# A change to a kernel

A Trainium2 kernel in Tile. Each change is traced through the code before it is run; then its result is given, and at the end why.

## The inputs

From the reference program:

~~~python
D_MODEL = 1024
BATCH = 1
SEQ = 512
DEPTH = 2
D_BRANCH = 512
M_HEADS = 4
M_HEAD_DIM = D_BRANCH // M_HEADS
M_CHUNK = 64
M_CONV = 4
R_BLOCKS = 8
R_BLOCK_DIM = D_BRANCH // R_BLOCKS
R_CONV = 4
R_C = 8.0
A_HEADS = 8
A_HEAD_DIM = D_BRANCH // A_HEADS
IDX_HEADS = 8
IDX_DIM = 64
TOPK_MAX = 256
Q_BLOCK = 128
ROPE_THETA = 10000.0
D_FF = 3 * D_MODEL
FFN_CONV = 3
EPS = 1e-6
IN_SPLITS = (
    2 * D_BRANCH,
    D_BRANCH,
    D_BRANCH,
    M_HEADS,
    M_HEADS,
    D_BRANCH,
    D_BRANCH,
    D_BRANCH,
    D_BRANCH,
    D_BRANCH,
    IDX_HEADS * IDX_DIM,
    IDX_DIM,
    IDX_HEADS,
    3 * D_MODEL,
)
N_IN = sum(IN_SPLITS)
CHUNK = 64
D_RWKV = D_MODEL // 2
HEAD_SIZE = 64
N_HEADS = D_RWKV // HEAD_SIZE
D_DECAY_LORA = max(32, int(round(1.8 * D_MODEL ** 0.5 / 32)) * 32)
D_AAA_LORA = max(32, int(round(1.8 * D_MODEL ** 0.5 / 32)) * 32)
D_MV_LORA = max(32, int(round(0.7 * D_MODEL ** 0.5 / 32)) * 32)
D_POOL = D_MODEL // 2
N_MOD = 6 * D_MODEL
def setup_inputs(seed=0):
    out = dict(first_inputs(seed))
    for name, value in second_inputs(seed + 1).items():
        if name != "x":
            out[name + "_2"] = value
    return out
def setup_inputs(seed=0):
    import zlib
    import numpy as np
    out = dict(_drawn_inputs(seed))
    spreads = {}
    factors = {'mlstm_conv_b': 5.5,
     'mlstm_i_bias': 64.0,
     'mlstm_norm': 5.305,
     'rglru_b_a': 44.713,
     'rglru_b_x': 23.775,
     'ffn_conv_b': 3.239,
     'norm_final': 2.729,
     'v_down_2': 2.987,
     'mu_v_2': 7.021,
     'w_up_2': 8.0,
     'a0_2': 8.0,
     'v0_2': 64.0,
     'v_up_2': 2.956,
     'k_k_2': 15.22,
     'k_a_2': 4.192,
     'lnx_g_2': 10.987,
     'lnx_b_2': 60.595,
     'pool_scale_2': 9.388,
     'norm_ffn': 4.118,
     'norm2_g_2': 3.491}
    for name, (base, spread) in spreads.items():
        noise = np.random.default_rng([zlib.crc32(name.encode()), seed]).standard_normal(out[name].shape)
        drawn = base * np.exp(spread * noise) if base else spread * noise
        out[name] = __import__('jax').numpy.asarray(drawn.astype(out[name].dtype))
    for name, factor in factors.items():
        out[name] = (out[name] * factor).astype(out[name].dtype)
    return out
~~~

## The kernel

This version passes the check below. Parts that the changes do not touch are left out, as marked.

~~~python
from contextlib import ExitStack, contextmanager
import ml_dtypes
import numpy as np
import concourse.bass as bass
import concourse.tile as tile
from concourse import mybir
from concourse._compat import with_exitstack
F32 = mybir.dt.float32
BF16 = mybir.dt.bfloat16
F32R = mybir.dt.float32r
I32 = mybir.dt.int32
ACTF = mybir.ActivationFunctionType
# ... lines 13 to 61 left out
UNITS = weight_units()
UIDX = {(k, g): i for i, (k, g, _, _) in enumerate(UNITS)}
VEC = {}
def _vec_plan():
# ... lines 66 to 70 left out
    for l in range(DEPTH):
# ... lines 72 to 74 left out
        for k, w in (("adab", 48), ("n1", 8), ("mu", 15), ("w0", 4), ("a0", 4), ("v0", 4), ("kk", 4), ("ka", 4),
                     ("rk", 4), ("lg", 4), ("lb", 4), ("ps", 4), ("n2", 8)):
# ... lines 77 to 98 left out
NC1 = _cst_plan(1, (("cmask", 128), ("dmask", 128), ("inv", 1), ("sgn", 1)))
NC2 = _cst_plan(2, (("bones", 128), ("hsel", 2), ("invc", 64)))
NC3 = _cst_plan(3, (("mA", 128), ("cs", 512)))
def consts():
# ... lines 103 to 116 left out
    inv = (10000.0 ** (-np.arange(0, 64, 2) / 64)).astype(np.float32)
    put("inv", inv[i % 32][:, None])
# ... lines 119 to 129 left out
def pack(inp):
# ... lines 131 to 150 left out
    for l in range(DEPTH):
# ... lines 152 to 235 left out
        pv(("n2", l), inp["norm2_g_2"][l])
# ... lines 237 to 264 left out
def kernel_body(ctx: ExitStack, tc: tile.TileContext, aps: dict, out: bass.AP, taps=None, stop=None,
                           start=None):
    nc = tc.nc
    V, A, G, T = nc.vector, nc.scalar, nc.gpsimd, nc.tensor
    taps = taps or {}
    cp = ctx.enter_context(tc.tile_pool(name="cp", bufs=1))
    wp = ctx.enter_context(tc.tile_pool(name="wp", bufs=2))
# ... lines 272 to 275 left out
    def phase(sb, ps):
        with ExitStack() as e:
# ... lines 278 to 289 left out
    def SM(name, n, bufs=4):
        return sp.tile([128, n], F32, name=name, tag=name, bufs=bufs)
    def MX(name, tag="lin", banks=1):
        return cur[tag][0].tile([128, banks * 512], F32, name=name, tag="p" + tag)
# ... lines 294 to 332 left out
    def split(src, nm, tag, scale=1.0, ltag=None):
        H = U(nm + "H", tag, dt=F32R)
        L = U(nm + "L", ltag or tag, dt=F32R)
        if isinstance(scale, float) and scale == 1.0:
            A.copy(H, src)
# ... lines 338 to 341 left out
        parted[:] = [i.ins]
        return H, L
    def wunit(key, g, tag=None, sub=None):
        sub = sub or V.tensor_tensor
        i = UIDX[key, g]
        _, _, kt, n = UNITS[i]
        w = kt * n
        raw = wp.tile([128, UNIT], F32, name="raw", tag="raw", bufs=3)
        if tag:
            hl = [[U("w" + p, tag, dt=F32R) for _ in range(2)] for p in "hl"]
        else:
            hl = [[wp.tile([128, UNIT // 2], F32R, name="w" + p, tag="w" + p, bufs=5) for _ in range(2)] for p in "hl"]
# ... lines 354 to 356 left out
        with tc.high_priority(offset=300):
            for j, (h, l) in enumerate(cut):
                sl = slice(j * q, (j + 1) * q)
                A.copy(h[:, :q], raw[:, sl])
# ... lines 361 to 368 left out
    later = []
    def run_later(n=None):
        if n and later:
            later[0][0] -= n
        while later and (n is None or later[0][0] <= 0):
            later.pop(0)[1]()
    newest = []
    def behind():
        return tc.issue_after(newest[0])
# ... lines 378 to 384 left out
    def lin_fm(*a, **k):
        for _ in lin_steps(*a, **k):
            pass
    def lin_steps(key, mts, hs, evac, first=0, last=0, tag="lin", fine=0):
# ... lines 389 to 395 left out
        def part(m, ps, sl, k):
# ... lines 397 to 399 left out
            newest[:] = [mm.ins]
            run_later(2 if sl is ALL else 1)
        if first:
            ps = [MX("lnt", t) for t in {"T2": ("T2",) * 3,
# ... lines 404 to 417 left out
        for m in range(first, mts - last):
# ... lines 419 to 421 left out
            ps = MX("lnt", t, 2)[:, :512] if t == "a2" else MX("lnt", t)
# ... lines 423 to 432 left out
        for sl in HALVES if last else ():
            for m in range(mts - last, mts):
                ps = MX("lnt", tag)
# ... lines 436 to 439 left out
    def lin_tokens(key, l, hs, evac):
        units = []
        ps = [MX("lnt", t) for t in ("pb", "pb", "lin", "lin")]
# ... lines 443 to 446 left out
        for a in (0, 2):
            for k in range(KD):
                wh, wl = units[k // 2](k % 2, ALL)
                for t in (a, a + 1):
                    o = slice(t * 128, t * 128 + 128)
                    with tc.issue_after(newest[0]) if newest and a == 0 else ExitStack():
# ... lines 453 to 458 left out
    def tm_steps(key, hs, evac, first=0, fine=0):
        pts = []
        def ev(m, ps):
            t = U("vT", "v")
            A.copy(t, ps)
            pts.append(t)
        yield from lin_steps(key, 4, hs, ev, first=first, fine=fine)
        for t in range(4):
            pt = MX("vt")
# ... lines 468 to 471 left out
    def rsqrt(v, n, nm, bufs=4):
        y = SM(nm + "y", n, bufs)
        t = SM(nm + "t", n, bufs)
        V.tensor_scalar(y.bitcast(I32), v.bitcast(I32), -0.5, float(0x5F3759DF), op0=ALU.mult, op1=ALU.add)
        for _ in range(3):
            V.tensor_mul(t, y, y)
            V.scalar_tensor_tensor(t, t, -0.5, v, op0=ALU.mult, op1=ALU.mult)
            V.scalar_tensor_tensor(y, t, 1.5, y, op0=ALU.add, op1=ALU.mult)
        return y
# ... lines 481 to 491 left out
    def bcast(r, dst, sl):
# ... lines 493 to 495 left out
        R = MX("R", first_of("pb", "ch", "nm"))
        T.matmul(R[:, sl], C("ones"), dg, start=True, stop=True)
        A.copy(dst[:, sl], R[:, sl])
    def rms_finish(sl, twice=False):
        ms = MX("ms", first_of("pb", "ch", "nm"))
        with behind() if newest else ExitStack():
# ... lines 502 to 504 left out
        newest[:] = [mm.ins]
# ... lines 506 to 511 left out
        r = rsqrt(v, n, "rms")
# ... lines 513 to 519 left out
    def normed(g, shift=None):
        hs = [(U("hH", "h", dt=F32R), U("hL", "h", dt=F32R)) for _ in range(KD)]
        def half(sl):
            for k in range(KD):
# ... lines 524 to 526 left out
                if shift is None:
                    A.copy(H, h)
                    if k in (1, 3, 5):
                        G.tensor_tensor(L, h, H.bitcast(F32), op=ALU.subtract)
                    else:
                        given[:] = [V.tensor_sub(L, h, H.bitcast(F32)).ins]
# ... lines 533 to 539 left out
    def norm_halves(name, l):
# ... lines 541 to 551 left out
        def one():
            later.extend([[D1, lambda: next(st[0])], [D2, spread]])
        def other():
            run_later()
            later.extend([[d3, lambda: next(st[1])], [d4, spread2]])
# ... lines 557 to 569 left out
    def taps_conv(ps, taps_w, bias, nt, tag="v"):
        y = U("cv", tag)
        A.activation(y, ps, ACTF.Identity, bias=bias, scale=taps_w[nt - 1])
# ... lines 573 to 582 left out
    def together(*gens):
        for _ in both(*gens):
            pass
    def lent(gen, n):
        for _ in range(n):
            if next(gen, gen) is gen:
                return
            yield
    def merge(*a, **k):
        for _ in merge_steps(*a, **k):
            pass
    def merge_steps(key_g, key_b, l, hs, ys, merged, tag, ytag, fine=0, done=None, bank="lin"):
        yhl = [split(y, "y", ytag, sc) for y, sc in ys]
        gt = []
        def evg(m, ps):
            t = U("gt", tag)
            A.activation(t, ps, ACTF.Tanh, scale=0.5)
            gt.append(t)
        def evb(m, ps):
# ... lines 602 to 605 left out
            else:
# ... lines 607 to 609 left out
                if done and m:
                    with tc.issue_after(i.ins):
                        done(m - 1)
        sg, sb = lin_steps((key_g, l), 8, hs, evg, tag=bank, fine=fine), lin_steps((key_b, l), 8, yhl, evb, tag=bank, fine=fine)
        for _ in range(8):
# ... lines 615 to 620 left out
    def rope_tables():
# ... lines 622 to 624 left out
        nc.sync.dma_start(pi32, bass.AP(tensor=aps["pos"].tensor, offset=aps["pos"].offset, ap=[[0, 128], [1, S]]))
        ang = U("ang", "t")
        V.tensor_copy(ang, pi32)
        V.tensor_scalar(ang, ang, C("inv"), None, op0=ALU.mult)
# ... lines 629 to 653 left out
    def rope(q, n, o, ps=None):
# ... lines 655 to 662 left out
    def rope_ev(lst, nm, tag):
        def ev(m, ps):
            q = U("rq", "t")
            A.copy(q, ps)
            o = U("ro", "t")
            i = rope(q, 128, o, ps)
            with tc.issue_after(i.ins):
# ... lines 670 to 675 left out
    def dsa_mask(j, qi, kid, wcol, masks):
        wd = 128 * (j + 1)
        acc = U("sc", "sc")
        for h in range(8):
            e, p = h % 2, h // 2
            ps = MX("is", "pb")
# ... lines 682 to 700 left out
    def dsa_attend(j, q, k, v, mk, yc):
        wd = 128 * (j + 1)
        pv = MX("pv", "pv")
        lgs, pts = {}, {}
        def logits(p):
            (qh, ql), (kh, kl) = q[p], k[p]
            at = MX("at", "a2", 2)
# ... lines 708 to 725 left out
        def transposed(h):
            tp = MX("tp", "pb")
# ... lines 728 to 730 left out
            A.copy(pts[h][:, :wd], tp[:, :wd])
# ... lines 732 to 750 left out
        for p in range(4):
            A.copy(yc[p][:, j * 128:j * 128 + 128], pv[:, p * 128:p * 128 + 128])
# ... lines 753 to 757 left out
    def mgates(smt, l, out):
# ... lines 759 to 765 left out
        A.activation(af[r], smt[rf], ACTF.Abs, bias=ifb[rf], scale=1.0)
        A.activation(af[r], af[r], ACTF.Exp, scale=-1.0)
        yield
        A.activation(af[r], af[r], ACTF.Ln, bias=1.0)
        ls = U("ls", "rl")
        V.tensor_scalar(ls[r], smt[rf], ifb[rf], 0.0, op0=ALU.add, op1=ALU.min)
        yield
        V.tensor_scalar(T1[r], smt[r], ifb[r], None, op0=ALU.add)
# ... lines 774 to 781 left out
        V.tensor_tensor_scan(m[r], ls[r], T1[r], 0.0, op0=ALU.add, op1=ALU.max)
# ... lines 783 to 786 left out
        A.activation(T1[rf], m[r], ACTF.Exp, scale=-1.0)
        yield
        Gt = [U("GtH", "t", dt=F32R), U("GtL", "fd", dt=F32R)]
        A.copy(Gt[0][r], ls[r])
# ... lines 791 to 794 left out
    def mlstm(T1, Gt, q, k, v, mo, ya):
        r = slice(64, 68)
        tp = MX("tc", "pb")
# ... lines 798 to 800 left out
        A.copy(col, tp.rearrange("p (t c) -> p t c", t=4)[:, :, 64:100])
        rest = iter(())
        for h in range(4):
            gb = MX("gb", "pb")
# ... lines 805 to 807 left out
            A.copy(gs, gb)
# ... lines 809 to 812 left out
            for i in range(4):
# ... lines 814 to 817 left out
                sp_ = MX("sp", "pb")
# ... lines 819 to 827 left out
            for j in range(4):
                o = MX("o", "pb")
                for i in range(j + 1):
                    T.matmul(o[:, :129], P[i][:, j * 128:j * 128 + 128], v[i][:, h, :], start=(i == 0), stop=(i == j))
                A.copy(num[:, j, :], o[:, :129])
# ... lines 833 to 844 left out
            rs = rsqrt(vv, 4, "mrs")
            V.tensor_mul(rd, rd, rs)
            yield
            def give(h, num, mv, rd):
# ... lines 849 to 851 left out
                for _ in range(3):
                    yield
                yt = MX("yt", "pb")
# ... lines 855 to 859 left out
        for _ in rest:
            yield
        yield
    def rglru(l, xc, gl):
# ... lines 864 to 869 left out
        A.activation(t0, t0, ACTF.Exp, scale=-1.0)
        A.activation(t0, t0, ACTF.Ln, bias=1.0)
        V.tensor_scalar(spl, lam, -1.0, 0.0, op0=ALU.mult, op1=ALU.max)
        V.tensor_add(spl, spl, t0)
        V.tensor_scalar(spl, spl, 2.0, None, op0=ALU.mult)
# ... lines 875 to 884 left out
        for i in range(4):
            tr.append(U("tr", "t"))
            ti = U("ti", "t")
            for nm, t, c in (("wa", tr[i], i), ("wx", ti, 4 + i)):
                ps = MX("rps", "pb")
                T.matmul(ps, wax[nm][:, i * 128:i * 128 + 128], xc[i], start=True, stop=True)
                A.activation(t, ps, ACTF.Tanh, bias=hb[:, c:c + 1], scale=0.5)
            dec.append(U("dec", "fm"))
            A.activation(dec[i], tr[i], ACTF.Exp, bias=ns[:, i:i + 1], scale=ns[:, i:i + 1])
            A.activation(tr[i], tr[i], ACTF.Tanh, bias=spl[:, i:i + 1], scale=spl[:, i:i + 1])
# ... lines 895 to 903 left out
    def ffn(l, hs, chunks, names, glu, upd, nxt):
        gs = [{} for _ in chunks]
        def beside_ada(m, ps):
            i = upd(m, ps)
            if ada_todo:
                ada_part(i.ins)
# ... lines 910 to 930 left out
    def add1(m, ps, sl=ALL):
        return V.tensor_add(x[m][:, sl], x[m][:, sl], ps[:, sl])
    def finishing(mts, upd, name, l):
        one, other = norm_halves(name, l)
        def f(m, ps, sl=ALL):
            i = upd(m, ps, sl)
            settled[:] = [i.ins]
            with tc.issue_after(i.ins):
# ... lines 939 to 944 left out
    def mix1(l):
# ... lines 946 to 949 left out
        tap(f"h{l}", [h for h, _ in hs])
        v = []
        def ev_v(t, ps):
            vt = U("v", "fd")
            A.copy(vt, ps)
# ... lines 955 to 959 left out
        lin_fm(("sm", l), 1, hs, lambda m, ps: A.copy(smt, ps))
        wcol = SM("wcol", 48, 1).rearrange("p (t c) -> p t c", t=4)
        def columns():
            tp = MX("wt")
            for t in range(4):
                T.transpose(tp[:, t * 128:t * 128 + 128], smt[:, t * 128:t * 128 + 128], ident)
            A.copy(wcol, tp.rearrange("p (t c) -> p t c", t=4)[:, :, 64:76])
# ... lines 967 to 973 left out
        def ev_qi(m, ps):
            rq = U("rq", "t")
            A.copy(rq, ps)
            roped.append(U("qo", "t"))
            i = rope(rq, 128, roped[m], ps)
            if m:
                with tc.issue_after(i.ins):
# ... lines 981 to 984 left out
        def heads(m):
            o = roped[m]
            qi.append([])
            for e in range(2):
                t = U("qe", "fm", dt=F32R)
                high, low = slice(64 * e, 64 * e + 64), slice(64 - 64 * e, 128 - 64 * e)
                A.copy(t[high], o[high])
                V.tensor_sub(t[low], o[high], t[high].bitcast(F32))
                qi[m].append(t)
        def chosen(pace):
            n = 0
            for _ in range(4):
                yield
            for j in (1, 2, 3):
                for _ in dsa_mask(j, qi, kid, wcol, masks):
# ... lines 1000 to 1010 left out
        fill = chosen((50, 60, 60))
        together(keys(), lent(fill, 60))
        yc = [U("yc", "fd") for _ in range(4)]
        cw, cb = VC("cw", l), VC("cb", l)
        qk, mv, mo = [], [], []
        def ev_qk(m, ps):
            y = taps_conv(ps, [cw[:, t * 8 + m:t * 8 + m + 1] for t in range(4)], cb[:, m:m + 1], 4)
            s = x[m]
            A.activation(s, y, ACTF.Tanh, scale=0.5)
            V.scalar_tensor_tensor(s, s, 1.0, y, op0=ALU.add, op1=ALU.mult)
            qk.append(s)
        def ev_mv(t, ps):
            vt = U("mv", "fm", (128, 4, 129))
            A.copy(vt[:, :, :128], ps.rearrange("p (h d) -> p h d", h=4))
            G.memset(vt[:, :, 128:129], 1.0)
            mv.append(vt)
        def ev_mo(m, ps):
            t = U("mo", "fm")
            A.activation(t, ps, ACTF.Tanh, scale=0.5)
# ... lines 1030 to 1042 left out
        later.append([18, parts_of_turned])
        for _ in lent(dense, 6):
            pass
        together(dsa(q, k, v, masks, yc), fill, gates(), dense)
# ... lines 1047 to 1052 left out
        def ev_rg(m, ps):
            gl.append(U("rg", "fd"))
            A.copy(gl[m], ps)
# ... lines 1056 to 1061 left out
        fill = beside()
        together(mlstm(*gated, qk[:4], qk[4:], mv, mo, ya), lent(fill, 42))
# ... lines 1064 to 1066 left out
        with tc.issue_after(settled[0]):
            V.tensor_scalar(mnh, VC("mn", l), 0.5, None, op0=ALU.mult)
        together(rglru(l, xc, gl), fill)
# ... lines 1070 to 1112 left out
    def ada_begin():
        csilu[:] = [U("csilu", "cs") for _ in range(2)]
        for i, t in enumerate(csilu):
            nc.sync.dma_start(t, bass.AP(tensor=aps["c"].tensor, offset=aps["c"].offset + i * 512, ap=[[0, 128], [1, 512]]))
            ct = U("ctanh", "ada")
            A.activation(ct, t, ACTF.Tanh, scale=0.5)
            V.scalar_tensor_tensor(t, ct, 1.0, t, op0=ALU.add, op1=ALU.mult)
            G.tensor_scalar(t, t, 0.5, None, op0=ALU.mult)
    def ada_part(after):
        if not csilu:
            ada_begin()
        l, g = ada_todo.pop(0)
        sm = SM("adah", 2)
        with tc.issue_after(after):
            for i, t in enumerate(csilu):
                w = U("adaw", "ada")
                nc.sync.dma_start(w, aps["ada"][l, g, :, i * 512:i * 512 + 512])
                V.tensor_tensor_reduce(out=w, in0=w, in1=t, scale=1.0, scalar=0.0, op0=ALU.mult, op1=ALU.add,
                                       accum_out=sm[:, i:i + 1])
            V.scalar_tensor_tensor(mods[l][:, g:g + 1], sm[:, 0:1], sm[:, 1:2], VC("adab", l)[:, g:g + 1], op0=ALU.add,
                                   op1=ALU.add)
            if g == 47:
                for i, n in enumerate(("n1", "n2")):
                    sc = mods[l][:, (8, 32)[i]:(16, 40)[i]]
                    V.scalar_tensor_tensor(gains[l][:, 8 * i:8 * i + 8], sc, 1.0, VC(n, l), op0=ALU.add, op1=ALU.mult)
    def small(nm, l, tag):
        t = U("sm_" + nm, tag)
        lo = SMALL[nm, l][0]
        nc.sync.dma_start(t, aps["small"][:, lo:lo + 512])
        return t
    vfd = dp.tile([4, 128, 512], F32, name="vfd")
    gd = dp.tile([4, 128, 512], F32, name="gd")
    def upd(md, o):
        def f(m, ps, sl=ALL):
            return V.scalar_tensor_tensor(x[m][:, sl], ps[:, sl], md[:, o + m:o + m + 1], x[m][:, sl], op0=ALU.mult,
                                          op1=ALU.add)
        return f
    def mix2(l):
        md = mods[l]
        hs = ready.pop()
        fused = l == 0
        vf, y = x[:4], x[4:]
        mu = VC("mu", l)
        om = SM("om", 15, 1)
        hb = SM("h2b", 13, 1)
        with tc.issue_after(settled[0]):
            V.tensor_scalar(om, mu, -1.0, 1.0, op0=ALU.mult, op1=ALU.add)
            for i, n in enumerate(("w0", "a0", "v0")):
                V.tensor_scalar(hb[:, 4 * i:4 * i + 4], VC(n, l), 0.5, None, op0=ALU.mult)
        def shift(y_, ps, c):
            A.activation(y_, ps, ACTF.Identity, bias=0.0, scale=om[:, c:c + 1])
            V.scalar_tensor_tensor(y_[:, 1:], ps[:, :S - 1], mu[:, c:c + 1], y_[:, 1:], op0=ALU.mult, op1=ALU.add)
        def shift_ev(lst, c0, nm, tag):
            def ev(m, ps):
                lst.append(U(nm, tag))
                shift(lst[m], ps, c0 + m)
            return ev
        ss, rr, kf = [], [], []
        wsm = {}
        def smalls():
            wsm.update({n: small(n, l, "f") for n in ("wa2", "gv")})
        begun.append(smalls)
        lin_fm(("2s", l), 3, hs, shift_ev(ss, 12, "ss", "f"), first=3)
        A.activation(ss[0][0:64], ss[0][0:64], ACTF.Tanh)
        for i in (1, 2):
            n = 128 if i == 1 else 96
            A.activation(ss[i][:n], ss[i][:n], ACTF.Tanh, scale=0.5)
            V.tensor_scalar(ss[i][:n], ss[i][:n], 0.5, 0.5, op0=ALU.mult, op1=ALU.add)
        rows = {"wup": ("wa2", 0, 64), "aup": ("wa2", 64, 128), "vup": ("gv", 96, 128)}
        def lora(nm, src, i, tag="T2"):
            ps = MX("lo", tag)
            n, lo, hi = rows[nm]
            T.matmul(ps, wsm[n][lo:hi, i * 128:i * 128 + 128], src[lo:hi], start=True, stop=True)
            return ps
        for k in range(KD):
            if fused:
                V.scalar_tensor_tensor(x[k], x[k], VC("nfin")[:, k:k + 1], sums[1], op0=ALU.mult, op1=ALU.mult)
            nc.sync.dma_start(xd[k], x[k])
        rw = Rwkv(l, ss, rr, kf, vf, y, lora, hb)
        def preps(p):
            while len(kf) <= p:
                yield
            yield from rw.prep(p)
# ... lines 1196 to 1201 stand in the diff
            A.activation(t, ps, ACTF.Identity, bias=0.0, scale=mu[:, 8 + m:9 + m])
            G.tensor_tensor(vf[m][:, 1:], vf[m][:, 1:], t[:, :S - 1], op=ALU.add)
            rw.values(m)
        def kr():
            banks = ("lin", "lin", "T2")
            yield from lin_steps(("2k", l), 4, hs, shift_ev(kf, 4, "kf", "f"), tag=banks, fine=2)
            yield from lin_steps(("2v", l), 4, hs, ev_vf, tag=banks, fine=2)
            yield from lin_steps(("2r", l), 4, hs, shift_ev(rr, 0, "rr", "f"), tag=banks, fine=2)
        together(kr(), *[preps(p) for p in range(4)])
        pwt = small("pw", l, "f")
# ... lines 1212 to 1220 stand in the diff
            V.tensor_tensor_scan(cs, C("ones")[:, 0:1].to_broadcast([128, S]), z, 0.0, op0=ALU.mult, op1=ALU.add)
            d = U("d", "v")
            V.tensor_mul(d[:, :win], cs[:, :win], C("invc", g * 16, g * 16 + win))
            V.tensor_sub(d[:, win:], cs[:, win:], cs[:, :S - win])
            V.tensor_sub(d[:, :win], d[:, :win], z[:, :win])
            V.scalar_tensor_tensor(d[:, win:], d[:, win:], 1.0 / win, z[:, win:], op0=ALU.mult, op1=ALU.subtract)
            def project():
                p2 = MX("p2")
                T.matmul(p2, pwt[:, g * 128:g * 128 + 128], d, start=True, stop=True)
                A.copy(z, p2)
                pooled.append(z)
            later.insert(0, [14, project])
        merged = [None] * 8
        psc = VC("ps", l)
# ... lines 1235 to 1241 stand in the diff
        def beside():
            yield from lin_steps(("2p", l), 4, hs, ev_p, tag=("lin", "T2"), fine=2)
            yield from lent(G0, 16)
            for n, st in enumerate(lin_steps(("2g1", l), 8, hs, ev_g1, fine=2)):
                yield
                if n % 2 and len(yhl1) < len(pooled) and n >= 22:
                    i = len(yhl1)
                    yhl1.append(split(pooled[i], "y", "f", psc[:, i:i + 1]))
        def tails():
            for _ in range(4):
                yield
            rw.tail()
# ... lines 1254 to 1260 stand in the diff
        yhl1 = []
# ... lines 1262 to 1270 stand in the diff
        for Q in range(NQ - 1):
            together(tails(), rw.chain(Q), rw.ready(Q + 1), lent(fill, 9))
        for _ in fill:
            pass
        run_later()
        while len(yhl1) < 4:
            i = len(yhl1)
            yhl1.append(split(pooled[i], "y", "f", psc[:, i:i + 1]))
        wg, sg = split(small("g0", l, "f"), "g", "f"), split(ss[1], "s", "f")
        wt, st = U("wt", "f", dt=F32R), U("st", "f", dt=F32R)
        for t, src, lo in ((wt, wsm["gv"], slice(32, 64)), (st, ss[2], slice(64, 96))):
            A.copy(t[0:96], src[0:96])
            V.tensor_sub(t[lo], src[lo], t[lo].bitcast(F32))
        together(tails(), rw.chain(NQ - 1), lin_steps(("2pr1", l), 8, yhl1, ev_b1, fine=2))
        def gate():
            for p in range(4):
                yield
                gp = MX("gp", "ch")
                o = slice(p * 128, p * 128 + 128)
                for i, (w_, s_) in enumerate(((wg[0], sg[0]), (wg[0], sg[1]), (wg[1], sg[0]), (wt[0:96], st[0:96]))):
                    T.matmul(gp, w_[:, o], s_, start=(i == 0), stop=(i == 3))
                V.scalar_tensor_tensor(y[p], y[p], VC("lb", l)[:, p:p + 1], gp, op0=ALU.add, op1=ALU.mult)
                yhl.append(split(y[p], "y", "f"))
        yhl = []
        for m in range(4):
            gt0[m] = U("gt0", "f")
            nc.sync.dma_start(gt0[m], gd[m])
        together(G0, gate())
        tap(f"2ya{l}", y)
        endstage(f"2mix{l}")
        for k in range(KD):
            nc.sync.dma_start(x[k], xd[k])
        def ev_b0(m, ps):
            t = U("mt", "f")
            i = V.scalar_tensor_tensor(t, gt0[m], 1.0, ps, op0=ALU.add, op1=ALU.mult)
            G.tensor_tensor(merged[m], merged[m], t, op=ALU.add)
            if m:
                with tc.issue_after(i.ins):
                    halve(m - 1)
        mhl = []
        def halve(m):
            mhl.append(split(merged[m], "m", "bk%d" % (m // 4), 0.5, "ar"))
        lin_fm(("2pr0", l), 8, yhl, ev_b0, tag="T2")
        halve(7)
        lin_fm(("2out", l), 8, mhl, finishing(8, upd(md, 16), "ffn2", l), last=4)
        tap(f"2xm{l}", x)
        endstage(f"2xm{l}")
    def ffn2(l):
        md = mods[l]
        hs = ready.pop()
        def glu(c, m, ps):
            y = U("sg", "y")
            A.activation(y, ps, ACTF.Silu)
            def fin(ps_u):
                V.tensor_mul(y, y, ps_u)
                return y, 1.0
            return fin
        ffn(l, hs, [4] * 5 + [2], ("2fg%d", "2fu%d", "2fd%d"), glu, upd(md, 40), ("mix2", l + 1) if l < DEPTH - 1 else ("final", 0))
        tap(f"2xf{l}", x)
    def c4(t):
# ... lines 1331 to 1336 stand in the diff
            self.l, self.ss, self.rr, self.kf, self.vf, self.y, self.lora, self.hb = l, ss, rr, kf, vf, y, lora, hb
            self.AR, self.BK, self.W, self.k2 = {}, {}, {}, {}
            self.ka = SM("ka", 8, 2)
            with tc.issue_after(settled[0]):
                V.tensor_scalar(self.ka[:, 0:4], VC("ka", l), 0.5, None, op0=ALU.mult)
                V.tensor_scalar(self.ka[:, 4:8], VC("ka", l), -0.5, 1.0, op0=ALU.mult, op1=ALU.add)
            self.eb = hb[:, 12:13]
            G.memset(self.eb, -0.5 * EXP_HALF)
            self.wc = SM("wc", self.NC * 4, 2).rearrange("p (c q) -> p c q", c=self.NC)
            self.AH, self.BKT, self.tails, self.sq, self.rn = {}, {}, [], [], []
            self.st = None
        def prep(self, p):
            l, ss, kf, lora, hb, NC = self.l, self.ss, self.kf, self.lora, self.hb, self.NC
            ps, ps2 = lora("wup", ss[0], p), lora("aup", ss[0], p)
            lw = U("lw", "f")
            A.activation(lw, ps, ACTF.Tanh, bias=hb[:, p:p + 1], scale=0.5)
            a = U("a", "f")
            A.activation(a, ps2, ACTF.Tanh, bias=hb[:, 4 + p:5 + p], scale=0.5)
            A.activation(lw, lw, ACTF.Identity, bias=self.eb, scale=-0.5 * EXP_HALF)
            Lc = U("Lc", "f")
            V.tensor_tensor_scan(Lc, C("cs"), lw, 0.0, op0=ALU.mult, op1=ALU.add)
            yield
            kcol = VC("kk", l)[:, p:p + 1]
            sq = U("ksq", "f")
            self.sq.append(A.activation(sq, kf[p], ACTF.Square, scale=kcol).ins)
            yield
            if p % 2 == 0:
                self.n2 = MX("n2", "ch")
            n2 = self.n2
            for t in range(4):
                T.matmul(n2[:, 8 * (p % 2) + 2 * t:8 * (p % 2) + 2 * t + 2], sq[:, t * 128:t * 128 + 128], C("hsel"),
# ... lines 1368 to 1380 stand in the diff
            yield
            yield
            Rn = MX("Rn", "ch")
            for t in range(4):
                T.transpose(Rn[:, t * 128:t * 128 + 128], rb[:, 2 * t:2 * t + 2].rearrange("p h d -> p (h d)"), ident)
            kk = U("kkn", "f")
            V.scalar_tensor_tensor(kk, kf[p], kcol, Rn, op0=ALU.mult, op1=ALU.mult)
            k2 = U("k2", "f")
            A.activation(k2, a, ACTF.Identity, bias=self.ka[:, 4 + p:5 + p], scale=self.ka[:, p:p + 1])
            V.tensor_mul(k2, k2, kf[p])
            W = U("W", "f")
            A.activation(W, Lc, ACTF.Exp)
            A.activation(Lc, Lc, ACTF.Exp, scale=-1.0)
            Wi = Lc
            V.scalar_tensor_tensor(a, a, 1.0, kk, op0=ALU.add, op1=ALU.mult)
            A.copy(self.wc[:, :, p], W.rearrange("p (c t) -> p c t", c=NC)[:, :, RWC - 1])
            yield
            for q in range(2):
                hs_ = slice(q * 256, q * 256 + 256)
                bk = U("bk", "bk%d" % q, (128, 4, 2, 64))
                for h in range(2):
                    r = slice(64 * h, 64 * h + 64)
                    V.scalar_tensor_tensor(bk[r, :, h], c4(a[r, hs_]), 0.5, c4(Wi[r, hs_]), op0=ALU.mult, op1=ALU.mult)
                    V.tensor_mul(bk[r, :, 1 - h], c4(k2[r, hs_]), c4(Wi[r, hs_]))
                ar = U("ar", "ar", (128, 4, 2, 64))
                V.tensor_mul(ar[:, :, 0, 1:], c4(W[:, hs_])[:, :, :RWC - 1], c4(kk[:, hs_])[:, :, 1:])
                A.copy(ar[:, :, 0, 0], c4(kk[:, hs_])[:, :, 0])
                self.BK[2 * p + q] = bk
                self.AR[2 * p + q] = ar
            self.W[p] = W
            self.k2[p] = k2
        def prep_r(self, p):
            rr = self.rr[p]
            for q in range(2):
                hs_ = slice(q * 256, q * 256 + 256)
                V.tensor_mul(self.AR[2 * p + q][:, :, 1], c4(self.W[p][:, hs_]), c4(rr[:, hs_]))
            V.scalar_tensor_tensor(rr, rr, VC("rk", self.l)[:, p:p + 1], self.k2[p], op0=ALU.mult, op1=ALU.mult)
        def values(self, p):
            vf, y = self.vf, self.y
            if self.l:
                nc.sync.dma_start(y[p], vfd[p])
                ps = self.lora("vup", self.ss[2], p, tag="ch")
                sv = U("sv", "f")
                A.activation(sv, ps, ACTF.Tanh, bias=self.hb[:, 8 + p:9 + p], scale=0.5)
                G.tensor_tensor(y[p], y[p], vf[p], op=ALU.subtract)
                V.scalar_tensor_tensor(sv, sv, 1.0, y[p], op0=ALU.add, op1=ALU.mult)
                V.scalar_tensor_tensor(vf[p], sv, 0.5, vf[p], op0=ALU.mult, op1=ALU.add)
# ... lines 1428 to 1434 stand in the diff
            self.states = [t.rearrange("p (i q v) -> p i q v", i=2, q=4)[:, i] for t in sums for i in range(2)]
        def invert(self):
            AR, BK, NC = self.AR, self.BK, self.NC
            room = U("room", "room", (128, 2 * S))
            src = self.inv = room.rearrange("q (t x) -> q t x", t=32)
            for c in range(NC):
                ams = [c4(MX("am", ("T2", "ch")[c % 2])) for _ in range(2)]
                for p in range(4):
                    for h in range(2):
                        r = slice(64 * h, 64 * h + 64)
                        T.matmul(ams[h][:, p], BK[2 * p + c // 4][r, c % 4].rearrange("p s t -> p (s t)"),
                                 AR[2 * p + c // 4][r, c % 4].rearrange("p s t -> p (s t)"), start=True, stop=True)
                for h in range(2):
                    ah = self.AH[c, h] = U("ah", "f", (128, 4, 128))
                    V.tensor_mul(ah, ams[h], msk("mA"))
                    for e in range(2):
                        r = slice(64 * h + 32 * e, 64 * h + 32 * e + 32)
                        A.activation(src[r, :, 4 * c:4 * c + 4],
                                     ah[r, :, 32 * e:32 * e + 32].rearrange("s p t -> s t p"), ACTF.Copy, scale=-1.0)
                if c % 2:
                    yield
            V.transpose(sums2, room)
            Tn = sums2.rearrange("q (t s) -> q t s", t=32)
            V.memset(sums2[:, ::33], 1.0)
            for j in range(1, 31):
                mid = 32 - (31 - j) // 2
                cut = [(lo, hi, U("tm", "f")[:, :(hi - lo) * j].rearrange("q (t s) -> q t s", t=hi - lo))
                       for lo, hi in ((j + 1, mid), (mid, 32)) if lo < hi]
                for lo, hi, m in cut:
                    V.tensor_tensor(m, Tn[:, lo:hi, j:j + 1].to_broadcast([128, hi - lo, j]),
                                    Tn[:, j:j + 1, :j].to_broadcast([128, hi - lo, j]), op=ALU.mult)
                for lo, hi, m in cut:
                    V.tensor_add(Tn[:, lo:hi, :j], Tn[:, lo:hi, :j], m)
                if j % 2 == 0:
                    yield
            V.transpose(room, sums2)
        def ready(self, Q):
            BK = self.BK
            tn = U("tn", "f", (128, 16, 32))
            X = U("X", "f", (128, 16, 32))
            px = MX("px", "T2").rearrange("p (q c) -> p q c", q=16)
            four = [(e, slice(64 * h, 64 * h + 32), slice(64 * h + 32, 64 * h + 64), self.AH[2 * Q + e, h])
                    for e in range(2) for h in range(2)]
            for n, (i, up, lo, ah) in enumerate(four):
# ... lines 1479 to 1485 stand in the diff
            yield
            for p in range(4):
                for i, up, lo, ah in four:
                    T.matmul(px[lo, 4 * i + p], ah[up, p, 32:64], tn[up, 4 * i + p], start=True, stop=True)
            A.copy(X[32:64, 0:8], px[32:64, 0:8])
            A.copy(X[96:128, 0:8], px[96:128, 0:8])
            yield
            for e in range(2):
                c = 2 * Q + e
                bt = c4(MX("bt", "T2"))
                for p in range(4):
                    T.transpose(bt[:, p], BK[2 * p + c // 4][:, c % 4].rearrange("p s t -> p (s t)"), ident)
                bkt = U("bkt", "f", (128, 4, 128))
                A.copy(bkt, bt)
                for p in range(4):
                    self.BKT[p, c] = bkt[:, p]
                yield
            p2 = MX("p2", "T2").rearrange("p (q c) -> p q c", q=16)
            for p in range(4):
                for i, up, lo, ah in four:
                    T.matmul(p2[up, 4 * i + p], X[lo, 4 * i + p], ah[lo, p, 32:64], start=True, stop=True)
            for i, up, lo, ah in four:
                A.activation(ah[up, :, 32:64], p2[up, 4 * i:4 * i + 4], ACTF.Copy, scale=-1.0)
            yield
        def chain(self, Q):
            AR, AH, BKT, wc, vf, y, NC = self.AR, self.AH, self.BKT, self.wc, self.vf, self.y, self.NC
            half = [slice(64 * h, 64 * h + 64) for h in range(2)]
            def pv4(t):
                return t[:, :256].rearrange("p (q v) -> p q v", q=4)
            vt = MX("vt", "ch")
            for p in range(4):
                T.transpose(vt[:, p * 128:p * 128 + 128], vf[p][:, Q * 128:Q * 128 + 128], ident)
            vts = U("vts", "f")
            A.copy(vts, vt)
            yield
            uvs, olds = [], []
            for e in range(2):
                uv = U("uv", "f", (128, 4, 2, 64))
                for h in range(2):
                    A.copy(uv[half[1 - h], :, h],
                           vts[half[e]].rearrange("p (q h d) -> p q h d", q=4, h=2)[:, :, h])
                uvs.append(uv)
            yield
            R = MX("R1", "ch").rearrange("p (e q v) -> p e q v", e=2, q=4)
            for e in range(2):
                for p in range(4):
                    for h in range(2):
                        T.matmul(R[half[h], e, p], AH[2 * Q + e, h][half[1 - h], p, 0:64], uvs[e][half[1 - h], p, h],
                                 start=True, stop=True)
            Rv = U("Rv", "f", (128, 2, 4, 64))
            A.activation(Rv, R, ACTF.Copy, scale=-1.0)
            yield
            for e in range(2):
                c = 2 * Q + e
                st, uv, Rs = self.st, uvs[e], Rv[:, e]
                olds.append(st)
                q, cc = c // 4, c % 4
                if st is not None:
                    R = pv4(MX("R", "ch"))
                    for p in range(4):
                        for h in range(2):
                            T.matmul(R[half[h], p], AR[2 * p + q][half[h], cc, 0], st[half[h], p], start=True, stop=True)
                    V.scalar_tensor_tensor(Rs, R, -1.0, Rs, op0=ALU.mult, op1=ALU.add)
                    yield
                up_ = pv4(MX("up", "ch"))
                for p in range(4):
                    for h in range(2):
                        T.matmul(up_[half[h], p], AH[c, h][half[h], p, 0:64], Rs[half[h], p], start=True, stop=True)
                A.copy(uv[half[0], :, 0], up_[half[0]])
                V.tensor_copy(uv[half[1], :, 1], up_[half[1]])
                yield
                if c < NC - 1:
                    sn = pv4(MX("sn", "ch"))
                    for p in range(4):
                        for h in range(2):
                            T.matmul(sn[half[h], p], BKT[p, c][:, half[h]], uv[:, p, h], start=True, stop=True)
                    new = self.states[c % 4]
                    w_ = wc[:, c].unsqueeze(2).to_broadcast([128, 4, 64])
                    if st is None:
                        V.tensor_mul(new, sn, w_)
# ... lines 1566 to 1570 left out
            yps = [MX("yp", "ch").rearrange("p (i q v) -> p i q v", i=2, q=4) for _ in range(2)]
# ... lines 1572 to 1583 left out
            for h in range(2):
                r = slice(0, 128)
                if olds[0] is None:
                    A.copy(yn[half[0], :, h], yps[h][half[0], 1])
                    r = half[1]
                A.copy(yn[r, :, h], yps[h][r, 1])
# ... lines 1590 to 1599 left out
            rs = rsqrt(vv, 8, "gn")
# ... lines 1601 to 1604 left out
            def tail():
                yt = MX("ytt", "ch")
# ... lines 1607 to 1614 left out
            else:
                for _ in range(5):
# ... lines 1617 to 1621 left out
    try:
        ps_f = dict(lin=4, nm=1, x=3)
        with phase(dict(rope=2), {}):
            for l in range(DEPTH):
                with phase(dict(fd=20, sc=3, rl=2, t=8, fm=16), dict(lin=2, pv=1, pb=3, a2=1)):
                    if l == 0:
                        one, other = norm_halves("mix1", 0)
                        def sumsq(sl):
# ... lines 1630 to 1637 left out
                            settled[:] = [V.tensor_add(sums[0][:, sl], acc[:, HALVES[0]], acc[:, HALVES[1]]).ins]
                        def tables():
                            with tc.issue_after(given[0]):
                                rope_tables()
                        def second():
# ... lines 1643 to 1647 left out
                            later.append([1, tables])
# ... lines 1649 to 1658 left out
        for l in range(DEPTH):
            with phase(dict(bk0=4, bk1=4, ar=8, room=1, f=33), dict(lin=2, ch=3, T2=3)):
# ... lines 1661 to 1681 left out
~~~

## The check

Each version is built for the chip and then run in the instruction-level simulator with its race detector on. The run must end, and the outputs must be finite and agree with the reference within bounds. A version can fail by a data race, a semaphore race, a deadlock, NaN or inf, wrong values, a read of memory that it has not written, or a refusal by the build. The simulator fills memory that was never written with NaN and refuses most reads of bytes that still belong to an earlier tile. Tile gives a tile its slot at its first write; tiles of one tag take their slots in the order in which the code first writes them, while other ready work may be reordered; a deadlock over slots is found when the kernel is built. The race detector takes semaphore waits and drains, with what follows from them, as order. Queue order serves between TensorE's matmuls and transposes, except in the row-tile case below; on another engine it does not order a compute instruction's write after an earlier compute instruction's read, whatever the distance. It also counts as data races, when nothing orders them, two engines on one PSUM bank and 32-partition quadrant, reads included; two matmuls from different row tiles of one tiling mode into one bank and quadrant; and two Pool instructions in which different Q7 cores both read or both write the same 16 partitions, the cores being counted from each operand's start partition. A wait on an engine's compute instruction covers its earlier compute instructions. Most reads of SBUF or PSUM bytes last written under another tensor's name are refused, padding included.

## Change 1, to the kernel above

~~~diff
--- before.py
+++ after.py
@@ -1196,6 +1196,8 @@
             while len(rr) <= p:
                 yield
             rw.prep_r(p)
+            yield
+            rw.bonus(p)
         def ev_vf(m, ps):
             t = U("vs", "v")
             A.activation(vf[m], ps, ACTF.Identity, bias=0.0, scale=om[:, 8 + m:9 + m])
@@ -1212,9 +1214,9 @@
         yb, pooled = [], []
         def ev_p(g, ps):
             z = U("yb2", "f")
-            A.copy(z, ps)
+            evicted[:] = [A.copy(z, ps).ins]
             yb.append(z)
-            later.append([20, lambda: pool(g)])
+            later.append([20 if g else 90, lambda: pool(g)])
         def pool(g):
             win, z = PW[g], yb[g]
             cs = U("cs", "v")
@@ -1235,7 +1237,7 @@
         gt1 = []
         def ev_g1(m, ps):
             gt1.append(U("gt1", "bk%d" % (m // 4)))
-            A.activation(gt1[m], ps, ACTF.Tanh, scale=0.5)
+            evicted[:] = [A.activation(gt1[m], ps, ACTF.Tanh, scale=0.5).ins]
         def ev_b1(m, ps):
             merged[m] = U("mg", "f")
             V.scalar_tensor_tensor(merged[m], gt1[m], 1.0, ps, op0=ALU.add, op1=ALU.mult)
@@ -1254,7 +1256,7 @@
         gt0 = [None] * 8
         def ev_g0(m, ps):
             gt0[m] = U("gt0", "v" if m < 4 else "f")
-            A.activation(gt0[m], ps, ACTF.Tanh, scale=0.5)
+            evicted[:] = [A.activation(gt0[m], ps, ACTF.Tanh, scale=0.5).ins]
             if m < 4:
                 nc.sync.dma_start(gd[m], gt0[m])
         G0 = lin_steps(("2g0", l), 8, hs, ev_g0, fine=2)
@@ -1262,9 +1264,7 @@
         fill = beside()
         for _ in lent(fill, 4):
             pass
-        together(rw.invert(), lent(fill, 27))
-        for m in range(4):
-            later.insert(m, [8, lambda m=m: rw.bonus(m)])
+        together(rw.invert(), lent(fill, 32))
         rw.begin()
         NQ = S // (2 * RWC)
         together(rw.ready(0), lent(fill, 5))
@@ -1331,6 +1331,7 @@
         return t.rearrange("p (c t) -> p c t", c=4)
     def msk(n, hi=128):
         return C(n)[:hi].unsqueeze(1).to_broadcast([hi, 4, CST[n][2] - CST[n][1]])
+    evicted = []
     class Rwkv:
         NC = S // RWC
         def __init__(self, l, ss, rr, kf, vf, y, lora, hb):
@@ -1368,13 +1369,13 @@
                          start=True, stop=True)
             if p % 2:
                 nv = SM("knv", 16, 2)
-                V.tensor_scalar(nv, n2[:, 0:16], 1e-24, None, op0=ALU.max)
-                self.rn.append(rsqrt(nv, 16, "kn", 2))
+                with tc.high_priority(offset=300):
+                    V.tensor_scalar(nv, n2[:, 0:16], 1e-24, None, op0=ALU.max)
+                    self.rn.append(rsqrt(nv, 16, "kn", 2))
             while len(self.rn) <= p // 2:
                 yield
             rn = self.rn[p // 2][:, 8 * (p % 2):8 * (p % 2) + 8]
-            for _ in range(3):
-                yield
+            yield
             rb = U("rnb", "f", (128, 8, 64))
             with tc.issue_after(self.sq[-1]):
                 A.copy(rb, rn.unsqueeze(2).to_broadcast([128, 8, 64]))
@@ -1428,7 +1429,7 @@
             else:
                 nc.sync.dma_start(vfd[p], vf[p])
         def bonus(self, p):
-            bp = MX("bp")
+            bp = MX("bp", "ch")
             T.matmul(bp, C("bones"), self.rr[p], start=True, stop=True)
             V.tensor_mul(self.y[p], self.vf[p], bp)
         def begin(self):
@@ -1479,7 +1480,8 @@
                 c = 2 * Q + i
                 for e, r in enumerate((up, lo)):
                     cp_ = (A.copy, V.tensor_copy, G.tensor_copy)[(2 * n + e) % 3] if Q else V.tensor_copy
-                    cp_(ah[r, :, 32 * e:32 * e + 32].rearrange("s p t -> s t p"), self.inv[r, :, 4 * c:4 * c + 4])
+                    with tc.issue_after(evicted[0]) if cp_ == A.copy else ExitStack():
+                        cp_(ah[r, :, 32 * e:32 * e + 32].rearrange("s p t -> s t p"), self.inv[r, :, 4 * c:4 * c + 4])
             yield
             for i, up, lo, ah in four:
                 V.transpose(tn[up, 4 * i:4 * i + 4], ah[up, :, 0:32])
~~~

### Trace

1. The diff, hunk by hunk.
- `preps`: after `rw.prep_r(p)`, a yield, then `rw.bonus(p)`. It touches `rr[p]`, `vf[p]`, `y[p]` and a PSUM tile.
- `ev_p`: records the ACT copy in `evicted`. The `later` delay becomes 90 for g = 0.
- `ev_g1`, `ev_g0`: record their ACT evacuations in `evicted`.
- After `beside()`: `lent(fill, 27)` becomes 32, and the four queued bonus entries go.
- `evicted = []` is added.
- `prep`: `nv`/`rsqrt` move into high priority, and three yields become one.
- `bonus`: the PSUM tag goes from `lin` (2) to `ch` (3).
- `ready`: ACT copies into `ah` get `tc.issue_after(evicted[0])`.

2. Bonus: does it now run before its inputs are final? `kr()` emits 2k, 2v and 2r in that order. `ev_vf` calls `rw.values(m)` inside the 2v evacuations. `while len(rr) <= p: yield` holds the generator until 2r has evacuated block p, so all four `values` calls precede `bonus(0)` in code. `prep_r(p)` scales `rr` by `rk` and then `bonus(p)` reads it. In layer 1, `y[p]` is loaded from `vfd` and read twice inside `values`; `bonus` overwrites it afterwards. The copies `dma_start(xd[k], x[k])` are earlier in code, and Tile orders the overwrite behind them. Closed by `while len(rr) <= p`.

3. Bonus bank: is VectorE given two PSUM inputs? `V.tensor_mul(self.y[p], self.vf[p], bp)` has SBUF `vf` and PSUM `bp`, one PSUM input. Can `ch` jam? The long-lived `ch` tile is `n2`, shared by an even and an odd prep. `bonus(p)` follows its own whole prep, and 2r starts only after the 2v steps. `n2` is one tile of three slots, and `Rn`, the `vup` tile and `bp` each have a reader emitted right after them. No cycle there.

4. `prep`: `self.rn.append(rsqrt(nv, 16, "kn", 2))` inside `high_priority` changes ordering preference only; `while len(self.rn) <= p // 2` still holds the even prep. With fewer yields, `rb` is simply written sooner. Closed.

5. `pool(0)` at 90: each full part removes 2 from the head entry, so 90 is 45 parts, and at 8 parts per output block that is between 5 and 6 blocks. Then `project` (14) and `pool(1)` (20) follow, and so on. Does `yhl1` reach 4? `run_later()` after the fill drains everything, and `while len(yhl1) < 4` completes it. Closed.

6. Length of the fill. How many steps does one output block take at `fine=2`? The body of `lin_steps` is partly left out, but the printed code bounds it. `beside` lends `G0` 16 steps; later `gt0[m]` for m < 4 is reloaded from `gd[m]`, which only `ev_g0` writes for m < 4, before the rest of `G0` runs. In the passing code all four evacuations therefore fall within 16 steps, at most 4 steps per block. `KD` = 8 parts at two per step gives exactly 4. So 2p takes steps 1 to 16, `G0` 17 to 32, 2g1 33 to 64, with `gt1[0]` evacuated by step 36 and `gt1[1]` by step 40.

7. Steps used before `ready(1)`. After the change: 4, then 32 beside `invert`, then 5 beside `ready(0)`: 41. Before it: 4 + 27 + 5 = 36. This takes `together` to exhaust each generator, as its use with `kr()` and `preps` requires. Hence at the first trip of `for Q in range(NQ - 1)`, `ready(1)` begins with `evicted[0]` being the evacuation of `gt1[1]`; `tails()` and `chain(0)` do not set it, and the fill comes last in each round.

8. Slots of `gt1`. `U("gt1", "bk%d" % (m // 4))` puts m = 0..3 in tag `bk0`, which has 4 slots. `prep` puts `bk` for q = 0, p = 0..3, into the same tag: all 4 are held by `BK[0], BK[2], BK[4], BK[6]`. Who reads them last? `invert` reads chunks 0..3 of them. `ready(Q)` reads `BK[2 * p + c // 4][:, c % 4]` with c = 2Q + e: Q = 0 reads chunks 0 and 1, Q = 1 reads chunks 2 and 3. `c // 4` is 0 for both. So each of the four slots is released only after the transposes into `bt` in `ready(1)` at e = 1. `gt1[0]` can be written only then, and `gt1[1]` likewise.

9. Is that already a deadlock without the new edge? In the earlier version `gt1[0]` could also stand in code before `ready(1)`; it waited for its slot while the other ready work of `ready(1)` went ahead. Nothing in `ready(1)` depended on the evacuation: `px` and `bt` use `T2`, not `lin`. So the early `gt1` alone closes harmlessly.

10. With the new edge: in `ready(1)`, `cp_` is index `(2 * n + e) % 3`, so n = 0, e = 0 is `A.copy`, and so are indices 3 and 6. The bound-method comparison `cp_ == A.copy` holds for these. Each is queued behind `evicted[0]`, the evacuation of `gt1[1]`, on the same engine. Therefore the copy into `ah[up, :, 0:32]` for n = 0 cannot issue before `gt1[1]`, which cannot issue before a `bk0` slot is free.

11. Does the release need that copy? The copy feeds `V.transpose(tn[up, 4 * i:4 * i + 4], ah[up, :, 0:32])`, and that `tn` is the moving operand of the first `px` matmul (p = 0, first of `four`). `px` is a `T2` tile whose first write precedes that of `bt`, also `T2`, in code. Tiles of one tag are first written in code order, so three `T2` slots do not let `bt` overtake `px`. The `bt` transposes are the very readers that release `bk0`.
The cycle is: `gt1[1]` evacuation → `bk0` release → `bt` transposes of `ready(1)` → first write of `px` → `tn` → ACT copy → `gt1[1]` evacuation. No link can be reordered away. If `evicted[0]` were `gt1[0]`, the cycle would be the same.

12. Remaining place: could `evicted[0]` be undefined in `ready(0)`? With Q = 0, `cp_` is always `V.tensor_copy`, so it is not evaluated; and `ev_p` has set it by `ready(1)`. No fault there. `ready(2)` and `ready(3)` are never reached.

13. Weighing: bonus, priority and pool timing close. The issue edge closes a slot cycle on `bk0` that the scheduler cannot escape, provided `gt1[0]` is emitted within 41 fill steps, which the `gd` reload bounds at 36. The only soft point is the unseen middle of `lin_steps`. The forecast is a deadlock over slots found when the kernel is built.

Verdict before the run: it deadlocks (chance of passing: 17 in 100).

### Result

The version deadlocked.

~~~text
DeadlockException: Deadlock detected!
Tile gt1_19947 (needed by I-19948, InstActivation from kernel.py::1240) is waiting for a slot of tag 'ubk0' of pool 'ubk0' (bufs=4); all of that tag's slots are held by bk_18783, bk_18810, bk_18963, bk_18985.
Tile p2_20008 (needed by I-20009, InstMatmult from kernel.py::1231) is waiting for a slot of tag 'plin' of pool 'plin' (bufs=2); all of that tag's slots are held by lnt_19915, lnt_19970.
Tile raw_20770 (needed by I-20775, InstDMACopy from kernel.py::356) is waiting for a slot of tag 'raw' (without tag= or offset=, a tile's tag is its name) of pool 'wp' (bufs=3); all of that tag's slots are held by raw_20294, raw_20471, raw_20601.
Tile wh_20296 (needed by I-20302, InstTensorCopy from kernel.py::360) is waiting for a slot of tag 'wh' (without tag= or offset=, a tile's tag is its name) of pool 'wp' (bufs=5); all of that tag's slots are held by wh_20037, wh_20038, wh_20185, wh_20186, wh_20295.
If the tiles on a line above must be live at the same time, raise bufs= for their tag or give some of them another tag.
  line 1680, in kernel: with _tile.TileContext(nc) as tc:
~~~

## Trying a fix

Step 11 found the cycle: gt1_19947, written by I-19948 at line 1240, waits for ubk0, held by four bk tiles. The edge set by ev_g1 in evicted closes it. Further down, the same record would tie ready(3) to a bk1 gt1. Only evacuations independent of ready may be recorded.

~~~diff
--- before.py
+++ after.py
@@ -1238,5 +1238,5 @@
         def ev_g1(m, ps):
             gt1.append(U("gt1", "bk%d" % (m // 4)))
-            evicted[:] = [A.activation(gt1[m], ps, ACTF.Tanh, scale=0.5).ins]
+            A.activation(gt1[m], ps, ACTF.Tanh, scale=0.5)
         def ev_b1(m, ps):
             merged[m] = U("mg", "f")
~~~

The ACT copies of ready(1) to ready(3) now follow the evacuation of gt0[3], whose v slot needs nothing from ready, so both the bk0 cycle and the later bk1 one open. The longer fill still puts two gt1 evacuations and one p2 on lin's two slots, but ready uses T2. Remaining risks are the unseen lines, the bonus on ch and the earlier rb in f. They weigh less than the removed edge. Chance of passing: 77 in 100.

The patched version passed the check.

The run confirms that the build ends and the check passes once `ev_g1` records nothing; the patched version was not run on a chip. The patch cures the fault and gives up the pacing of the `ready` copies behind 2g1. "Only evacuations independent of ready may be recorded" is too strict: one waiting on an earlier `ready` is safe. The link from `ready(3)` to a `bk1` `gt1`, and "whose v slot needs nothing from ready", rest partly on left-out lines.

## Why change 1 failed

The deciding rule comes from the code: an ordering edge must not lead to an instruction whose slot is freed only by work behind that edge. Before the change the ACT copies of `ready(1)` had no edge to any evacuation, so an early `gt1` could wait for its slot while they went ahead.

On a chip. The build stops while the instructions are being ordered, so no program exists and nothing reaches a chip.

The trace in hindsight. Steps 8 to 11 decided it, and the message confirms the slots held by `bk` tiles. Step 11 holds in "the first `px` matmul (p = 0, first of `four`)": the lines of `ready` that stand in the diff hold no earlier write of `px`. Step 6 rested on the left-out body of `lin_steps`: its 4 steps per block is a bound from the `gd` reload, and the totals 41 and 36 recount correctly. Step 12 is wrong in "`ready(2)` and `ready(3)` are never reached": the slots are given when the `TileContext` is left (line 1680), so both were already in the traced code, and only the ordering of their instructions was not completed. The failing run does not print which `gt1` `evicted[0]` held. The patched version drops that record, keeps the fill of 32, and passes, so the longer fill did not need shortening.

To carry over. When a change adds `tc.issue_after` on a recorded instruction, check which tag that instruction's output tile needs and whether the readers that free its slots stand behind the new edge.
